# A change to a kernel

A Trainium2 kernel in Tile. Each change is traced through the code before it is run; then its result is given, and at the end why.

## The inputs

From the reference program:

~~~python
D_MODEL = 1024
BATCH = 1
SEQ = 256
DEPTH = 4
DEC_BATCH = 8
DEC_SEQ = 8
PAST_LEN = 2048
PAGE_SIZE = 128
F32 = jnp.float32
N_MIXERS = 4
N_META = 16
CHUNK = 128
EXPAND = 2
D_INNER = EXPAND * D_MODEL
NORM_EPS = 1e-6
L_LRU = (DEPTH + 3) // 4
L_S5 = (DEPTH + 2) // 4
L_RWKV = (DEPTH + 1) // 4
L_RET = DEPTH // 4
LRU_CONV_W = 4
LRU_BLOCKS = 16
LRU_BLOCK = D_INNER // LRU_BLOCKS
LRU_C = 8.0
S5_GROUP = 16
S5_GROUPS = D_INNER // S5_GROUP
S5_STATE = 64
RWKV_HEAD = 64
RWKV_HEADS = D_INNER // RWKV_HEAD
RWKV_DECAY_LORA = 64
RWKV_A_LORA = 64
RWKV_LN_EPS = 64e-5
RET_HEADS = 4
RET_DK = D_MODEL // RET_HEADS
RET_DV = D_INNER // RET_HEADS
ROPE_BASE = 10000.0
kernel_name = 'hybrid_lru_s5_rwkv7_retention_step'
~~~

## The kernel

This version passes the check below. Parts that the changes do not touch are left out, as marked.

~~~python
import itertools, math
from contextlib import ExitStack
import numpy as np
import concourse.bass as bass
import concourse.tile as tile
from concourse import mybir
from concourse._compat import with_exitstack
F32 = mybir.dt.float32
F32R = mybir.dt.float32r
AF = mybir.ActivationFunctionType
ALU = mybir.AluOpType
PSUM = bass.MemoryType.PSUM
DRAM = bass.MemoryType.DRAM
P = 128
# ... lines 15 to 18 left out
NS = 8
TS = 8
NSAM = NS * TS
NMETA = 16
NP = 272
N = NSAM + NP
EPS = 1e-6
LN_EPS = 64e-5
CB = 11
XP = NS * CB
XW = XP + 3 + NP
CW = XW - 3
NPAIR = 64
SN = 64
SC = 16
# ... lines 34 to 40 stand in the diff
NB = 384
HB = 32
LR_ = 64
NH = 4
DK = 256
DV = 512
# ... lines 47 to 67 left out
def layout(i):
    a = {}
    vec = Vecs()
    x = np.concatenate([i["x_sample"].reshape(NSAM, D), i["meta_tokens"], i["x_prompt"].reshape(-1, D)], axis=0)
# ... lines 72 to 83 left out
    vec.add("lam", part_cols(i["lru_lam"][0]))
# ... lines 85 to 92 left out
    def gn(t):
        return t.reshape(NPAIR, 2, SN).transpose(1, 2, 0).reshape(P, NPAIR)
    ldt = np.broadcast_to(i["s5_log_dt"][0][:, None], (2 * NPAIR, SN))
    a["l1_a"] = np.ascontiguousarray(np.stack([gn(ldt), gn(i["s5_a_re"][0]), gn(i["s5_a_im"][0])], axis=1))
    a["l1_b"] = np.ascontiguousarray(np.stack(
        [i[n][0].reshape(NPAIR, 2, SN, SC).transpose(1, 2, 0, 3).reshape(P, NPAIR, SC) for n in ("s5_b_re", "s5_b_im")], axis=2))
    a["l1_c"] = np.ascontiguousarray(np.stack(
        [i[n][0].reshape(NPAIR, 2, SC, SN).transpose(1, 3, 0, 2).reshape(P, NPAIR, SC) for n in ("s5_c_re", "s5_c_im")], axis=2))
    a["l1_d"] = np.ascontiguousarray(i["s5_d"][0].reshape(NPAIR, 2 * SC).T)
    a["l1_s"] = np.ascontiguousarray(np.stack(
        [i[n][0].reshape(NS, NPAIR, 2, SN).transpose(2, 3, 1, 0).reshape(P, NPAIR, NS) for n in ("state_s5_re", "state_s5_im")], axis=1))
# ... lines 104 to 122 left out
    same = np.tile((ti[:, None] // TS == ti[None] // TS).astype(np.float32), (1, 2))
    gm = np.stack([lower * same, lower, lower], axis=1)
    a["l2_gm"] = np.ascontiguousarray(np.concatenate([gm, gm], axis=0))
    bm = np.tile((ti[:, None] // TS == np.arange(NS)[None]).astype(np.float32), (2, 1))
    a["l2_bm"] = np.ascontiguousarray(np.concatenate([bm, np.tile(np.eye(2, dtype=np.float32), (P // 2, 1))], axis=1))
    keep = np.ones((P, N), np.float32)
    keep[:, 0:NSAM:TS] = 0.0
    keep[:, NSAM::CH] = 0.0
# ... lines 131 to 141 left out
def retention_consts():
    half = DK // 2
    inv = np.float32(10000.0) ** (-np.arange(half, dtype=np.float32) / np.float32(half))
    tok = np.concatenate([np.tile(np.arange(TS), NS), np.arange(NP)])
    seq = np.concatenate([np.repeat(np.arange(NS), TS), np.full(NP, NS)])
    pos = np.concatenate([PAST + tok[:NSAM], tok[NSAM:]]).astype(np.float32)
    ang = (pos[:, None] * inv[None]).astype(np.float32).T.astype(np.float64)
    cs = np.stack([np.cos(ang), np.sin(ang)], axis=1).astype(np.float32)
    mask = np.zeros((P, NH, NM), np.float32)
    dec = np.zeros((P, NH, 3), np.float32)
    qd = np.zeros((P, NH, NSAM), np.float32)
    for h, lg in enumerate(LOG_G):
        for (c0, n), o in zip(TILES, MOFF):
            keys, qs = np.arange(c0, c0 + n), np.arange(0 if c0 == 0 else c0, N)
            d = tok[None, qs] - tok[keys, None]
            ok = (seq[None, qs] == seq[keys, None]) & (d >= 0)
            mask[:n, h, o : o + len(qs)] = np.where(ok, np.exp(np.maximum(d, 0) * lg) / math.sqrt(DK), 0.0)
            last = np.where(seq[keys] < NS, TS - 1, NP - 1)
            dec[:n, h, MOFF.index(o)] = np.exp((last - tok[keys]) * lg) / math.sqrt(DK)
        qd[:, h] = np.exp((tok[:NSAM] + 1.0) * lg)[None]
    return np.ascontiguousarray(cs), mask, dec, qd
OUTS = [
# ... lines 164 to 166 left out
    ("s5", (P, 2, NPAIR, NS + 1)),
# ... lines 168 to 173 left out
def collect(r):
    y = r["y"].transpose(2, 1, 0).reshape(N, D)
    out = [y[NSAM + NMETA :].reshape(1, -1, D), y[:NSAM].reshape(NS, TS, D)]
    pr, sa = [], []
    def both(p, s):
        pr.append(p[None])
        sa.append(s[None])
    conv = r["lru_conv"].transpose(2, 3, 1, 0).reshape(NS + 1, 3, E)
    both(conv[NS:], conv[:NS])
    h = r["lru_h"].transpose(2, 1, 0).reshape(NS + 1, E)
    both(h[NS:], h[:NS])
    s5 = r["s5"].reshape(2, SN, 2, NPAIR, NS + 1).transpose(2, 4, 3, 0, 1).reshape(2, NS + 1, 2 * NPAIR, SN)
    both(s5[0, NS:], s5[0, :NS])
    both(s5[1, NS:], s5[1, :NS])
    sh = r["shift"].transpose(2, 1, 0).reshape(NS + 1, D)
    both(sh[NS:], sh[:NS])
    both(r["wkv_p"].reshape(2, HD, KE, HD).transpose(2, 0, 3, 1).reshape(1, 2 * KE, HD, HD),
         r["wkv_s"].reshape(2, HD, KE, NS, HD).transpose(3, 2, 0, 4, 1).reshape(NS, 2 * KE, HD, HD))
    both(r["ret_p"].transpose(0, 2, 1, 3).reshape(1, NH, DK, DV),
         r["ret_s"].transpose(1, 0, 3, 2, 4).reshape(NS, NH, DK, DV))
    return out + pr + sa
MUL, ADD, SUB = ALU.mult, ALU.add, ALU.subtract
# ... lines 196 to 225 left out
    def tile(self, shape, dtype, tag, name, bufs=None):
        return self.pool.tile(shape, dtype, tag=tag, name=name, bufs=self.n[tag])
def banks(k, **n):
# ... lines 229 to 231 left out
    k.ps = k.ps2 = Banks(k.psx.enter_context(k.tc.tile_pool(name="ps", bufs=1, space=PSUM)), n)
def make_ctx(ctx, tc, A, at):
    k = K()
    k.nc, k.tc, k.A = tc.nc, tc, A
# ... lines 236 to 248 left out
    nc.sync.dma_start(k.x[:, KD // 2 :], A["x"][:, KD // 2 :])
    nc.sync.dma_start(k.vec, A["vec"])
    nc.gpsimd.dma_start(k.ident, A["ident"])
    nc.gpsimd.memset(k.ones, 1.0)
    k.dram = ctx.enter_context(tc.tile_pool(name="dram", bufs=1, space=DRAM))
# ... lines 254 to 261 stand in the diff
            t = c.tile([P, 1], F32, name=f"b{len(k.cst)}")
            nc.gpsimd.memset(t, v)
            k.cst[v] = t
        return k.cst[v]
    k.bias = bias
# ... lines 267 to 273 left out
TABLES = {0: (AF.Exp, AF.Tanh), 3: (AF.Sqrt,), 5: (AF.Ln,), 6: (AF.Ln, AF.Exp), 9: (AF.Sin,), 18: (AF.Silu, AF.Tanh), 11: (AF.Gelu_apprx_tanh, AF.Tanh)}
def place_tables(nc):
    every = {f for s in TABLES.values() for f in s}
    for block in nc.main_func.blocks:
        ins = [i for i in block.instructions if i.engine == mybir.EngineType.Activation]
        uses = [(n, i.func) for n, i in enumerate(ins) if isinstance(i, mybir.InstActivation) and i.func in every]
        loads, have = {}, ()
        sets = {n: i.act_func_set_id for n, i in enumerate(ins) if isinstance(i, mybir.InstLoadActFuncSet)}
        at = 0
        for u, (n, f) in enumerate(uses):
# ... lines 284 to 286 left out
            if f in have:
                continue
            runs = {s: next((r for r, (_, g) in enumerate(uses[u:]) if g not in fs), len(uses)) for s, fs in TABLES.items()}
# ... lines 290 to 318 left out
def split_weight(k, st, eng=None, pool=None, bufs=2, tags=("whi", "wlo"), parts=None):
    hi, lo = parts or ((pool or k.wp).tile([P, 8, P], F32R, tag=t, name=t, bufs=bufs) for t in tags)
    hf, lf = (t.rearrange("p a b -> p (a b)")[:, : st.shape[1]] for t in (hi, lo))
    k.nc.scalar.copy(hf, st)
    n = st.shape[1]
    at = (0, 5 * n // 8, n) if eng == "both" else (0, n)
    for e, a, b in zip((k.nc.vector, k.nc.gpsimd) if eng == "both" else (eng or k.nc.vector,), at, at[1:]):
        e.tensor_tensor(lf[:, a:b], st[:, a:b], hf[:, a:b].bitcast(F32), op=ALU.subtract)
    return hi, lo
def weights_ahead(k, seq, first=1, place={}):
    raw = [load_weight(k, *seq[n][1:]) for n in range(2)]
    parts = []
    for n in range(len(seq)):
        if n + 2 < len(seq):
            raw.append(load_weight(k, *seq[n + 2][1:]))
        while len(parts) < min(n + 1 + (n >= first), len(seq)):
# ... lines 335 to 343 left out
        for _ in dense_steps(k, out, weight(k, w, m, b, n, eng=eng), xh, xl, b, n):
# ... lines 345 to 359 left out
def split(k, hi, lo, src, eng=None):
    k.nc.scalar.copy(hi, src)
    (eng or k.nc.vector).tensor_tensor(lo, src, hi.bitcast(F32), op=ALU.subtract)
def rstd_of(k, ms, scale, eps, name, load=True):
# ... lines 364 to 367 left out
    nc.scalar.activation(r, ms, AF.Ln, bias=k.bias(eps), scale=scale)
    nc.scalar.activation(r, r, AF.Exp, bias=0.0, scale=-0.5)
# ... lines 370 to 396 left out
    for j, _ in enumerate(pre_norm(k, l, pin)):
# ... lines 398 to 404 left out
        for _ in range(2 if j > 2 else 0):
# ... lines 406 to 408 left out
    for _ in behind:
# ... lines 410 to 472 left out
    nc.scalar.activation(ln, ms, AF.Ln, bias=k.bias(EPS), scale=1.0 / D)
    nc.scalar.activation(r, ln, AF.Exp, bias=0.0, scale=-0.5)
# ... lines 475 to 477 left out
        nc.scalar.activation(rr, ln, AF.Exp, bias=0.0, scale=-1.0)
# ... lines 479 to 483 left out
        for t, (src, f, kw) in zip((ln, ln, k.r), ((ms, AF.Relu, {}), (ln, AF.Ln, dict(bias=k.bias(EPS), scale=1.0 / D)), (ln, AF.Exp, dict(bias=0.0, scale=-0.5)))):
# ... lines 485 to 492 left out
    for eng, xs, zs, r_ in shares:
# ... lines 494 to 506 left out
def layer0(k, O, prep):
    nc, tc, A = k.nc, k.tc, k.A
# ... lines 509 to 511 left out
    for _ in pre_norm(k, 0):
        pass
    ws = k.ws
    with ExitStack() as ctx:
# ... lines 516 to 521 left out
        lam = V(k, "lam")
# ... lines 523 to 551 left out
        ab, bb, yh, yl = [], [], [], []
# ... lines 553 to 564 left out
        def conv(e_, u, pu):
            us = u[:, :XP].rearrange("p (b c) -> p b c", c=CB)
            nc.scalar.copy(us[:, :, 3:], seqs(pu[:, :NSAM]))
            nc.scalar.copy(u[:, XP + 3 :], pu[:, NSAM:])
            nc.gpsimd.tensor_copy(oc[:, e_, :NS], us[:, :, TS:])
            nc.gpsimd.tensor_copy(oc[:, e_, NS], u[:, XW - 3 :])
            xc = w2.tile([P, CW], F32, tag="xc", name="xc", bufs=LAG + 1)
            nc.scalar.activation(xc, u[:, :CW], AF.Identity, bias=V(k, "cb", e_), scale=V(k, "cw0", e_))
# ... lines 573 to 575 left out
        def gates(e_):
# ... lines 577 to 584 left out
            nc.scalar.activation(tr, pr, AF.Tanh, bias=hba[:, e_ : e_ + 1], scale=0.5)
            nc.scalar.activation(ti, pi, AF.Tanh, bias=hbx[:, e_ : e_ + 1], scale=0.5)
            ab.append(etile(f"a{e_}"))
            bb.append(etile(f"b{e_}"))
            nc.scalar.activation(ab[e_][:, 1:], tr, AF.Exp, bias=c4[:, e_ : e_ + 1], scale=c4[:, e_ : e_ + 1])
            nc.scalar.activation(tb[:, e_], tr, AF.Tanh, bias=c2[:, e_ : e_ + 1], scale=c2[:, e_ : e_ + 1])
            nc.vector.scalar_tensor_tensor(bb[e_][:, 1:], ti, 1.0, xc, op0=ALU.add, op1=ALU.mult)
            nc.vector.scalar_tensor_tensor(bb[e_][:, 1:], ab[e_][:, 1:], 1.0, bb[e_][:, 1:], op0=ALU.add, op1=ALU.mult)
            nc.gpsimd.memset(ab[e_][:, 0 : XP + 1 : CB], 0.0)
            yield
        for e_ in range(KE):
# ... lines 596 to 598 left out
            pu = k.ps.tile([P, 512], F32, tag="mm", name="pu")[:, :N]
            before = gates(e_ - LAG) if e_ >= LAG else iter(())
            for j, _ in enumerate(whole_steps(k, pu, next(ws), blocks(k.xn))):
# ... lines 602 to 605 left out
            conv(e_, us[e_], pu)
        pgs = [None] * KE
        def gate(e_, before=iter(())):
            pgs[e_] = k.ps.tile([P, 512], F32, tag="mm", name="pg")[:, :N]
            for j, _ in enumerate(whole_steps(k, pgs[e_], next(ws), blocks(k.xn))):
# ... lines 611 to 620 left out
        for j in range(4):
            tf = tb[:, 4 * j : 4 * j + 4].rearrange("p a b -> p (a b)")
            nc.scalar.activation(tf, tf, AF.Sqrt, bias=0.0, scale=0.25)
# ... lines 624 to 627 left out
        for e_ in range(KE):
            a_, b_ = ab[e_], bb[e_]
# ... lines 630 to 632 left out
            nc.gpsimd.tensor_copy(oh[:, e_, :NS], b_[:, TS : XP : CB])
# ... lines 634 to 637 left out
            hs = b_[:, 1 : 1 + XP].rearrange("p (b c) -> p b c", c=CB)[:, :, :TS]
            nc.vector.tensor_tensor(seqs(tg[:, :NSAM]), hs, seqs(tg[:, :NSAM]), op=ALU.mult)
            nc.vector.tensor_tensor(tg[:, NSAM:], b_[:, 1 + XP :], tg[:, NSAM:], op=ALU.mult)
# ... lines 641 to 643 left out
            if e_ + 4 < KE:
                gate(e_ + 4)
                continue
# ... lines 647 to 654 left out
        for _ in prep:
# ... lines 656 to 663 left out
def layer1_weights(k, pools):
    nc, tc, A = k.nc, k.tc, k.A
# ... lines 666 to 668 left out
    scratch = pe.tile([P, 2 * QP * P // NPAIR, NPAIR], F32, tag="vs", name="scratch")
    taken = [0]
    def small(name, n=1):
        taken[0] += n
        return scratch[:, taken[0] - 1] if n == 1 else scratch[:, taken[0] - n : taken[0]]
    def tt(o, a, b, op, eng=nc.vector):
        eng.tensor_tensor(o, a, b, op=op)
# ... lines 676 to 682 stand in the diff
    tt(mag, dt, are, MUL)
    nc.scalar.activation(mag, mag, AF.Exp, scale=0.25)
    tt(mag, mag, mag, MUL)
    tt(mag, mag, mag, MUL)
    tt(ang, dt, aim, MUL)
    lam = [None] + [small(f"lam{n}", 2) for n in range(1, 5)]
    magic = 1.5 * 2.0**23
    yield
    for n, (shift, off) in enumerate(((0.25, math.pi / 2), (0.0, 0.0))):
        kq, r = small(f"kq{n}"), small(f"rr{n}")
        nc.vector.tensor_scalar(kq, ang, 1.0 / (2 * math.pi), shift, op0=MUL, op1=ADD)
        nc.vector.tensor_scalar(kq, kq, magic, None, op0=ADD)
# ... lines 695 to 702 stand in the diff
        tt(t[2], xr, li, MUL, eng)
        tt(t[3], xi, lr, MUL, eng)
        for o in o_re:
            tt(o[0], o[1](t[0]), o[1](t[1]), SUB, eng)
        for o in o_im:
            tt(o[0], o[1](t[2]), o[1](t[3]), ADD, eng)
    one = lambda o: [(o, lambda x: x)]
    st = [small(f"st{n}") for n in range(4)]
# ... lines 711 to 718 stand in the diff
    l1m, den = small("l1m"), small("den")
    nc.vector.tensor_scalar(l1m, lam[1][:, 0], 1.0, None, op0=SUB)
    tt(den, are, are, MUL)
    tt(st[0], aim, aim, MUL)
    tt(den, den, st[0], ADD)
    nc.vector.reciprocal(den, den)
    tt(st[0], l1m, are, MUL)
    tt(st[1], lam[1][:, 1], aim, MUL)
    tt(st[0], st[0], st[1], ADD)
    tt(f[:, 0], st[0], den, MUL)
    tt(st[2], lam[1][:, 1], are, MUL)
    tt(st[3], l1m, aim, MUL)
    tt(st[2], st[2], st[3], SUB)
    tt(f[:, 1], st[2], den, MUL)
    yield
    G = pp.tile([P, 2, NPAIR, TC], F32, name="G")
    H = pp.tile([P, 2, NPAIR, TC], F32, name="H")
    nc.vector.tensor_copy(G[:, :, :, TC - 1], f)
    for s_ in range(TC - 1):
        cmul(one(G[:, 0, :, s_]), one(G[:, 1, :, s_]), lam[TC - 1 - s_][:, 0], lam[TC - 1 - s_][:, 1], f[:, 0], f[:, 1], st, nc.vector)
    for d_ in range(TC):
        nc.gpsimd.tensor_copy(H[:, :, :, d_], lam[d_ + 1])
    yield
    dcol = pp.tile([2 * SC, NPAIR], F32, name="dcol")
# ... lines 743 to 747 left out
    nc.gpsimd.dma_start(dK.rearrange("p (q a) b -> p q (a b)", a=QP),
                        bpad.rearrange("p a r g x -> p (a r g x)")[:, None].to_broadcast([P, NPAIR // QP, QP * SN]))
# ... lines 750 to 757 left out
    for q in range(NPAIR // QP):
        ps_ = slice(q * QP, (q + 1) * QP)
        b, c0 = bc_[q]
        if (q + 1) * QP < NPAIR:
            load(q + 1)
        c = pc.tile([P, QP, 2, 5, SC], F32, tag="c", name="c")
        vt = pc.tile([P, QP, 2, SC, TC], F32, tag="vt", name="vt")
        t = [pc.tile([P, QP, TC, SC], F32, tag=f"t{n}", name=f"t{n}") for n in range(2)]
        u = [pc.tile([P, QP, TC, SC], F32, tag=f"u{n}", name=f"u{n}") for n in range(2)]
        wide = [P, QP, TC, SC]
        def products(o, x, m, op, eng, t):
            tt(t[0], x[0][:, :, None].to_broadcast(wide), m[0][:, ps_, :, None].to_broadcast(wide), MUL, eng)
            tt(t[1], x[1][:, :, None].to_broadcast(wide), m[1][:, ps_, :, None].to_broadcast(wide), MUL, eng)
            tt(o, t[0], t[1], op, eng)
        products(vt[:, :, 0].rearrange("p q x s -> p q s x"), (b[:, :, 0], b[:, :, 1]), (G[:, 0], G[:, 1]), SUB, nc.vector, t)
        nc.gpsimd.tensor_scalar(c0[:, :, 1], c0[:, :, 1], -1.0, None, op0=MUL)
        nc.gpsimd.tensor_copy(c[:, :, :, 0], c0)
        products(c[:, :, 0, 1:], (c0[:, :, 0], c0[:, :, 1]), (H[:, 0], H[:, 1]), ADD, nc.gpsimd, u)
        yield
        products(vt[:, :, 1].rearrange("p q x s -> p q s x"), (b[:, :, 0], b[:, :, 1]), (G[:, 1], G[:, 0]), ADD, nc.vector, t)
        products(c[:, :, 1, 1:], (c0[:, :, 1], c0[:, :, 0]), (H[:, 0], H[:, 1]), SUB, nc.gpsimd, u)
# ... lines 779 to 785 left out
        for h in range(QP // 4):
# ... lines 787 to 789 left out
            nc.scalar.copy(vs[:, o0 + 4 * h : o0 + 4 * h + 4], pt.rearrange("p (a b) -> p a b", b=P))
            g = slice(h * SN, (h + 1) * SN)
            (nc.gpsimd.tensor_copy, nc.scalar.copy)[h](bpad[g, :, :, h, :], vt[g, :, :, :, TC - 1])
# ... lines 793 to 796 left out
        for j in range(QP):
            o = pk[: 2 * SC, j * SN : (j + 1) * SN]
            for ri in range(2):
                nc.tensor.matmul(o, bpad[:, j, ri].rearrange("p g x -> p (g x)"),
                                 c[:, j, ri, :4].rearrange("p d x -> p (d x)"), start=ri == 0, stop=ri == 1)
        nc.scalar.copy(kq, pk[: 2 * SC].rearrange("p (a b) -> p a b", b=SN))
        dd = pe.tile([2 * SC, QP, SC], F32, tag="dd", name="dd")
        tt(dd, eye[:, None, :].to_broadcast([2 * SC, QP, SC]), dcol[:, ps_, None].to_broadcast([2 * SC, QP, SC]), MUL, nc.gpsimd)
        tt(kq[:, :, :SC], kq[:, :, :SC], dd, ADD, nc.gpsimd)
        yield
        for gp in range(2):
            g = slice(gp * SN, (gp + 1) * SN)
            for ri in range(2):
                if o0 > 0:
                    nc.sync.dma_start(dV[g, (q - 1) * QP : (q + 1) * QP, ri], vs[ri * SN : (ri + 1) * SN, :, g])
        if k0 == 3 * QP:
            for gp in range(2):
                for s_ in range(TC):
                    r0, p4 = gp * SN + s_, slice((q - 3) * QP, (q + 1) * QP)
                    nc.sync.dma_start(dK[r0 : (gp + 1) * SN : TC, p4, s_ * SC :], ks[gp * SC : (gp + 1) * SC, :, : (TC - s_) * SC])
                    if s_ % 2:
                        yield
def layer1(k, O):
    nc, tc, A = k.nc, k.tc, k.A
# ... lines 821 to 826 left out
    pm = mid.enter_context(tc.tile_pool(name="l1mid", bufs=1))
    ws_in = weights_ahead(k, [("both" if m == 1 else None if 9 < m else nc.vector, A["l1_in"], m) for m in range(2 * KE)] +
                       [(nc.vector, A["l1_glu"], m) for m in range(2)], 2, {2: dict(pool=pm, bufs=1, tags=("Z2", "Z3"))})
# ... lines 830 to 836 left out
    def tt(o, a, b, op):
        nc.vector.tensor_tensor(o, a, b, op=op)
    du = dr.tile([NPAIR, 2 * SC, TC, NZ], F32, name="du")
    CP = 16
    dy = [dr.tile([TC, 2 * SC * CP, NC], F32, name=f"dy{n}") for n in range(NPAIR // CP)]
    sg = keep.tile([P, KE, N], F32, name="l1sg")
    hgb = keep.tile([P, KE], F32, name="hgb")
# ... lines 844 to 905 stand in the diff
            nc.sync.dma_start(vw, dV[:, q0 : q0 + 4])
            for ri in range(2):
                pv = k.ps2.tile([P, 512], F32, tag="aux", name="pv")[:, : 4 * NZ]
# ... lines 909 to 915 stand in the diff
    def back(p0):
        nc.scalar.dma_start(U[:, p0 : p0 + 4 * EB], du[p0 : p0 + 4 * EB].rearrange("q x s c -> (x s) q c"))
    k.nc = nc = InOrder(tc.nc, tc, ("tensor", "gpsimd", "scalar"))
    todo = {}
# ... lines 920 to 932 left out
            k.xn = k.xpool.enter_context(tc.tile_pool(name="xn1", bufs=1, side="right")).tile([P, KD, N], F32, name="x_n1")
            for j in range(KD):
                nc.vector.scalar_tensor_tensor(k.xn[:, j], k.x[:, j], V(k, "pre1", j), k.r, op0=MUL, op1=MUL)
        return whole_steps(k, out, w, blocks(k.xn))
# ... lines 937 to 956 stand in the diff
            for at, js in enumerate(((2, 6), (2, 6), (2, 6), (1, 4, 7))):
                todo.setdefault(e_ + 4 + at, {}).update((j, g) for j in js)
    def gate(e_, step):
        pg = k.ps.tile([P, 512], F32, tag="mm", name="pg1")[:, :N]
        for j, _ in enumerate(products(pg, next(ws_in), KE + e_)):
# ... lines 962 to 964 left out
        else:
            nc.scalar.activation(steps(sg[:, e_]), by_chunk(pg), AF.Tanh, scale=0.5)
            nc.vector.scalar_tensor_tensor(steps(sg[:, e_]), steps(sg[:, e_]), 1.0, by_chunk(pg), op0=ADD, op1=MUL)
    NQ = NPAIR // CP
    ws = []
    def load(q):
        ow = ot.tile([P, 4, 2, SN], F32, tag="ow", name="ow", bufs=5)
        tw = ot.tile([P, 4, SN], F32, tag="tw", name="tw")
        nc.sync.dma_start(ow, dO[:, q * 4 : (q + 1) * 4])
        nc.sync.dma_start(tw, dK[:, q * 4 : (q + 1) * 4])
        ws.append((ow, tw))
    def outputs(q):
        ys = w2.tile([P, CP * NC], F32, tag="ys", name="ys").rearrange("p (a c) -> p a c", c=NC)
        for h in range(CP // 4):
            py = k.ps2.tile([P, 512], F32, tag="aux", name="py")[:, : 4 * NZ]
            p0 = q * CP + 4 * h
            if p0 // 4 + 2 < NPAIR // 4:
# ... lines 982 to 998 stand in the diff
                eng = nc.sync
                eng.dma_start(dy[q][s_].rearrange("(q g x) c -> g x q c", g=2, x=SC)[gp], ys[r0 : r0 + SC])
    load(0)
    load(1)
    work = [outputs(q) for q in range(NQ)]
    def step(n):
        for _ in range(n):
            while work and next(work[0], work) is work:
# ... lines 1007 to 1026 left out
        for _ in y:
            pass
    k.xpool.close()
    nc.gpsimd.dma_start(O["s5"], so)
# ... lines 1031 to 1044 left out
    for e_ in range(KE + 1):
# ... lines 1046 to 1057 left out
        for m, o in enumerate(first):
# ... lines 1059 to 1065 left out
    for e_ in range(KE):
# ... lines 1067 to 1072 left out
        nc.scalar.activation(tg, pz, AF.Tanh, bias=hgb[:, e_ : e_ + 1], scale=0.5)
        nc.vector.scalar_tensor_tensor(sg[:, e_], tg, 1.0, sg[:, e_], op0=ADD, op1=MUL)
# ... lines 1075 to 1078 left out
def layer2(k, O):
    nc, tc, A = k.nc, k.tc, k.A
# ... lines 1081 to 1098 left out
    nc.vector.tensor_scalar(om, V(k, "r_k_a"), -1.0, 1.0, op0=MUL, op1=ADD)
    ss = [slice(0, HD), slice(HD, P)]
# ... lines 1101 to 1143 left out
    pw = ph.enter_context(tc.tile_pool(name="l2p1w", bufs=1))
    pb = ph.enter_context(tc.tile_pool(name="l2p1b", bufs=1))
# ... lines 1146 to 1148 left out
    kk, kp, cp, em, sa = (pb.tile([P, NB], F32, name=n) for n in ("kk", "kp", "cp", "em", "sa"))
    names = (("w", 1, AF.Tanh), ("a", 4, AF.Identity))
    w1 = il.tile([P, 2 * HB * HB], F32, tag="LT", name="w1s").rearrange("p (g j s r) -> p g j s r", j=KD, s=2, r=LR_)
    for s_, (n, mu, _) in enumerate(names):
# ... lines 1153 to 1157 left out
        for n, _, _ in names:
# ... lines 1159 to 1194 left out
    def invert(n):
        rows = slice(n * P, (n + 1) * P)
        LT = il.tile([P, 2 * HB * HB], F32, tag="LT", name="LT").rearrange("p (r k c) -> p r k c", k=2, c=HB)
        L, T = LT[:, :, 0], LT[:, :, 1]
# ... lines 1199 to 1213 left out
        nc.scalar.activation(L, L, AF.Copy, scale=half[:, :1])
        nc.sync.dma_start(dZ.rearrange("p u g j r c -> (p u g j) (r c)")[rows], LT.rearrange("p r k c -> p (r k c)"))
    def chain(p, pk_, pw_, pa_, pr_):
        ar, bk = AR[p % NF], BK[p % NF]
        def tl(name, bufs=1):
            return pw.tile([P, N], F32, tag=name, name=name, bufs=bufs)
# ... lines 1220 to 1224 left out
        nc.scalar.activation(lw, lw, AF.Ln, bias=1.0)
# ... lines 1226 to 1235 left out
        nc.scalar.activation(sg_, sg_, AF.Ln, bias=1.0)
# ... lines 1237 to 1311 left out
    for s_, (n, _, act) in enumerate(names):
# ... lines 1313 to 1321 left out
    for _ in product:
# ... lines 1323 to 1371 left out
        for j, _ in enumerate(made if n else range(KD)):
# ... lines 1373 to 1391 left out
    for _ in lane:
# ... lines 1393 to 1405 left out
    fx = right.enter_context(tc.tile_pool(name="l2fx", bufs=1, side="right"))
    NIN = 3
# ... lines 1408 to 1413 left out
    rw = twp.enter_context(tc.tile_pool(name="l2rw", bufs=NIN, side="right"))
    tw = twp.enter_context(tc.tile_pool(name="l2tw", bufs=2, side="right"))
    yh, yl = [None] * KE, [None] * KE
    st = {}
    def load(p):
# ... lines 1419 to 1421 left out
        s.P = rw.tile([P, NB + CH + N], F32, tag="P", name="Pr", bufs=NIN + 1)
        s.L = rw.tile([P, NU, HB], F32, tag="L", name="L21", bufs=2)
        s.Z = rw.tile([P, NU, CH], F32, tag="Z", name="Zr", bufs=NIN + 1)
# ... lines 1425 to 1442 left out
    def before(p, x=None):
# ... lines 1444 to 1449 left out
        ab = Ab[p % 2]
        for hp in range(2):
            nc.gpsimd.tensor_copy(ab[ss[hp], :, hp], s.A0[ss[hp]].rearrange("p w (b t) -> p b w t", t=TS))
        for _ in range(3):
# ... lines 1454 to 1475 left out
        for _ in range(3):
# ... lines 1477 to 1498 left out
    def recur(p):
# ... lines 1500 to 1503 left out
        for u in range(NU):
# ... lines 1505 to 1511 left out
            if u > 1:
                py = [s.Y[h, u * CH : (u + 1) * CH] for h in ss]
# ... lines 1514 to 1539 left out
            py = [s.Y[h, u * CH : (u + 1) * CH] for h in ss]
# ... lines 1541 to 1548 left out
        for _ in range(NT - 3 * NU):
# ... lines 1550 to 1566 left out
    def after(p):
        s = st.pop(p)
        def halves(tag):
            return [tw.tile([P, N], F32R, tag=tag + t, name=tag + t, bufs=1) for t in "hl"]
# ... lines 1571 to 1579 left out
        pm = k.ps.tile([P, 512], F32, tag="ln", name="pm")[:, :N]
        nc.tensor.matmul(pm, less, cl, start=True, stop=False)
        nc.tensor.matmul(pm, less, ch, start=False, stop=True)
# ... lines 1583 to 1636 left out
    for i, (w, p, xh, xl) in enumerate(items):
# ... lines 1638 to 1647 left out
        lane, turns = (lanes[0], (1, 2)) if i < 11 else (lanes[1], (0, int(i == 12)))
        for _ in range(turns[0]):
# ... lines 1650 to 1654 left out
        for j, _ in enumerate(dense_steps(k, out, parts[i], xh, xl)):
            if j % 4 == 3 and steps_ and next(steps_[0], steps_) is steps_:
                steps_.pop(0)
        for _ in range(turns[1]):
# ... lines 1659 to 1661 left out
        for _ in g:
# ... lines 1663 to 1722 left out
    for i, _ in enumerate(after(KE - 1)):
# ... lines 1724 to 1726 left out
        for _ in range(PLAN["tail"][i]):
# ... lines 1728 to 1733 left out
        for _ in g:
            pass
    for j in range(2):
        for _ in dense_steps(k, pz[3], W[KE + 6 + j], yh, yl, 8 * j):
# ... lines 1738 to 1746 left out
def layer3(k, O):
    nc, tc, A = k.nc, k.tc, k.A
# ... lines 1749 to 1751 left out
    dKS = dr.tile([NH, NSAM, 4, DK], F32, name="dKS")
    dVS = dr.tile([NH, NSAM, 4, DV], F32, name="dVS")
    ep = ctx.enter_context(tc.tile_pool(name="l3e", bufs=1))
    yh = [ep.tile([P, N], F32R, name=f"y3h{e}") for e in range(KE)]
    yl = [ep.tile([P, N], F32R, name=f"y3l{e}") for e in range(KE)]
    mid = ExitStack()
    fx = mid.enter_context(tc.tile_pool(name="l3fx", bufs=1))
    hw = mid.enter_context(tc.tile_pool(name="l3hw", bufs=2))
    h1 = mid.enter_context(tc.tile_pool(name="l3h1", bufs=1))
# ... lines 1761 to 1767 stand in the diff
    cs = fx.tile([P, 2, N], F32, name="cs3")
    dec = fx.tile([P, NH, 3], F32, name="dec")
    qd = fx.tile([P, NH, NSAM], F32, name="qd")
    nc.sync.dma_start(cs, A["l3_cs"])
    nc.sync.dma_start(dec, A["l3_dec"])
    nc.sync.dma_start(qd, A["l3_qd"])
    prs = [k.ps.tile([P, 512], F32, tag="mm", name="pr3")[:, :N] for _ in range(2)]
    first, third = weight(k, A["l3_k"], 0), load_weight(k, A["l3_q"], 0)
    staggered(k, 3, lambda x: dense_steps(k, prs[0], first, *x), lambda x: dense_steps(k, prs[1], weight(k, A["l3_k"], 1, eng="both"), *x))
    xh, xl = blocks_of(k)
    given = [(prs.pop(0), None), (prs.pop(0), None), (None, split_weight(k, third, pool=h1, bufs=1, tags=("po", "VS")))]
    def roped(w, h, o, eng):
        t = [h1.tile([P, N], F32, tag=f"ro{n}", name=f"ro{n}") for n in range(2)]
        for n in range(2):
# ... lines 1782 to 1788 left out
            if n == 1:
                eng.tensor_tensor(o[:, 0], o[:, 0], t[0], op=SUB)
                eng.tensor_tensor(o[:, 1], o[:, 1], t[1], op=ADD)
            yield
    def halves(name, shape, src, eng=None):
        out = [hw.tile(shape, F32R, tag=name + t, name=name + t, bufs=1) for t in "hl"]
        split(k, *out, src, eng)
# ... lines 1796 to 1800 left out
    def keys(h):
# ... lines 1802 to 1806 left out
        return kr, krs, q, halves("qs", [P, 2, N], q)
# ... lines 1808 to 1817 left out
    def run(g, n=None):
        while n != 0:
# ... lines 1820 to 1824 left out
    states, begun, rest = {}, [], []
    def load(i):
        if i not in states and i < NH * NS:
            states[i] = sp.tile([P, 2, DV], F32, tag="s3", name="s3")
            nc.sync.dma_start(states[i], A["l3_s"][i // NS, i % NS])
    def normed(h, ts, acc, sq):
        ms = k.ps.tile([P, 512], F32, tag=("y0", "aux")[h + 1 == NH], name="ms3")[:, :N]
        for e, t in enumerate((acc, sq)):
# ... lines 1833 to 1836 left out
            nc.gpsimd.tensor_tensor(ts[e], ts[e], r, op=MUL)
            split(k, yh[m], yl[m], ts[e])
    nxt, vw = run(keys(0)), None
    for h in range(NH):
        kr, krs, q, qp = nxt
# ... lines 1842 to 1848 stand in the diff
            for d in range(2):
                nc.tensor.transpose(pt[:w, d * P : (d + 1) * P], kr[:, d, c0 : c0 + w], k.ident)
            t = k.sm.tile([P, N], F32, tag="xn", name="kwt")[:w, :DK]
            nc.vector.tensor_scalar(t, pt[:w], dec[:w, h, n : n + 1], None, op0=MUL)
            split(k, kw[:w, n, 0], kw[:w, n, 1], t, nc.gpsimd)
        pv = [k.ps.tile([P, DV], F32, tag="Y", name=f"pv3{n}") for n in range(3)]
        for c in range(KD // 2):
# ... lines 1856 to 1859 left out
            else:
# ... lines 1861 to 1864 left out
                ms = slice(MOFF[n], MOFF[n] + N - c0)
# ... lines 1866 to 1873 left out
            for j in range(2):
                kk = 2 * c + j
                first, last = kk == 0, kk == KD - 1
                for n, (c0, w) in enumerate(TILES):
                    t = slice(c0, c0 + w)
                    nc.tensor.matmul(pv[n][:w], xh[kk][:, t], lo[:, j], start=first, stop=False)
                    nc.tensor.matmul(pv[n][:w], xl[kk][:, t], hi[:, j], start=False, stop=False)
                    nc.tensor.matmul(pv[n][:w], xh[kk][:, t], hi[:, j], start=False, stop=last)
# ... lines 1882 to 1884 left out
        for n, (c0, w) in enumerate(TILES):
            split(k, v[:w, n, 0], v[:w, n, 1], pv[n][:w])
        VS = h1.tile([P, 2, DV], F32R, tag="VS", name="VS")
        nc.gpsimd.dma_start(dKS[h].rearrange("t (r s) c -> t r (s c)", s=2),
                            kw[:NSAM, 0].bitcast(F32).rearrange("t s c -> t (s c)")[:, None].to_broadcast([NSAM, 2, 2 * DK]))
        for s_ in range(2):
            nc.gpsimd.dma_start(dVS[h, :, 2 * s_ : 2 * s_ + 2], v[:NSAM, 0, s_].bitcast(F32)[:, None].to_broadcast([NSAM, 2, DV]))
# ... lines 1892 to 1895 left out
        for e in range(4):
            for n, (c0, w) in enumerate(TILES):
                three(pY[e][:, c0:], [v[:w, n, t, e * P : (e + 1) * P] for t in range(2)], [t[:w, MOFF[n] : MOFF[n] + N - c0] for t in sc], n == 0, False)
        po = h1.tile([P, 2, DV], F32, tag="po", name="po")
        for d in range(2):
            pp = k.ps.tile([P, DV], F32, tag=("y0", "aux")[d], name="pp")
            for n, (c0, w) in enumerate(TILES):
                r = slice(NSAM, w) if n == 0 else slice(0, w)
                three(pp, [kw[r, n, t, d * P : (d + 1) * P] for t in range(2)], [v[r, n, t] for t in range(2)], n == 0, n == 2)
            nc.scalar.copy(po[:, d], pp)
        nc.gpsimd.dma_start(O["ret_p"][h], po)
        gg, kg = gates(h), keys(h + 1) if h + 1 < NH else iter(())
        def read(b):
# ... lines 1909 to 1915 stand in the diff
            if b + LA < NS:
                load(i + LA)
            if b + 1 < NS:
                read(b + 1)
            s = states.pop(i)
            for d in range(2):
                pn = k.ps.tile([P, DV], F32, tag="aux", name="pn")
                nc.tensor.matmul(pn, KS[:, b, d * P : (d + 1) * P], VS[:, b // 4], start=True, stop=True)
                nc.vector.scalar_tensor_tensor(s[:, d], s[:, d], math.exp(TS * LOG_G[h]), pn, op0=MUL, op1=ADD)
            nc.gpsimd.dma_start(O["ret_s"][h, b], s)
            if b + 2 == NS:
                y0 = h1.tile([P, 2, DV], F32, tag="po", name="y0")[:QW, 0]
                nc.scalar.copy(y0, read.py0)
            if b == NS - 1:
# ... lines 1930 to 1935 left out
                for e in range(4):
                    sq = k.sm.tile([P, N], F32, tag="sq", name="sq") if e else acc
                    nc.scalar.square(sq, pY[e])
                    if 0 < e < 3:
                        (nc.vector if h + 1 == NH else nc.gpsimd).tensor_tensor(acc, acc, sq, op=ADD)
# ... lines 1941 to 1955 left out
            if b + 2 == NS:
                for e in range(4):
                    nc.tensor.matmul(pY[e][:, :NSAM], y0[:, e * P : (e + 1) * P], k.ident[:QW, :NSAM], start=False, stop=True)
# ... lines 1959 to 1983 left out
def build(ctx, tc, A, O, at, layers=4):
    k = make_ctx(ctx, tc, A, at)
    with ExitStack() as pre:
        pools = [pre.enter_context(tc.tile_pool(name=f"l1pre{n}", bufs=b)) for n, b in enumerate((1, 1, 1))]
# ... lines 1988 to 2007 left out
~~~

## The check

Each version is built for the chip and then run in the instruction-level simulator with its race detector on. The run must end, and the outputs must be finite and agree with the reference within bounds. A version can fail by a data race, a semaphore race, a deadlock, NaN or inf, wrong values, a read of memory that it has not written, or a refusal by the build. The simulator fills memory that was never written with NaN and refuses most reads of bytes that still belong to an earlier tile. Tile gives a tile its slot at its first write; tiles of one tag take their slots in the order in which the code first writes them, while other ready work may be reordered; a deadlock over slots is found when the kernel is built. The race detector takes semaphore waits and drains, with what follows from them, as order. Queue order serves between TensorE's matmuls and transposes, except in the row-tile case below; on another engine it does not order a compute instruction's write after an earlier compute instruction's read, whatever the distance. It also counts as data races, when nothing orders them, two engines on one PSUM bank and 32-partition quadrant, reads included; two matmuls from different row tiles of one tiling mode into one bank and quadrant; and two Pool instructions in which different Q7 cores both read or both write the same 16 partitions, the cores being counted from each operand's start partition. A wait on an engine's compute instruction covers its earlier compute instructions. Most reads of SBUF or PSUM bytes last written under another tensor's name are refused, padding included.

## Change 1, to the kernel above

~~~diff
--- before.py
+++ after.py
@@ -34,7 +34,7 @@
 TC = 4
 NC = N // TC
 NCP = NP // TC
-NZ = 3 * NS + NCP
+NZ = 2 * NS + NCP
 HD = 64
 CH = 64
 NU = 6
@@ -254,8 +254,9 @@
     k.dV = k.dram.tile([P, NPAIR, 2, SN], F32, name="dV")
     k.dO = k.dram.tile([P, NPAIR, 2, SN], F32, name="dO")
     k.dK = k.dram.tile([P, NPAIR, SN], F32, name="dK")
-    k.LR = c.tile([P, 2, NPAIR], F32, name="LR")
+    k.LR = c.tile([P, NPAIR], F32, name="LR")
     k.LI = c.tile([P, 2, NPAIR], F32, name="LI")
+    k.UW = c.tile([P, 3, NPAIR], F32, name="UW")
     k.cst = {}
     def bias(v):
         if v not in k.cst:
@@ -676,7 +677,7 @@
     a3 = small("a3", 3)
     nc.sync.dma_start(a3, A["l1_a"])
     are, aim = a3[:, 1], a3[:, 2]
-    dt, mag, ang = small("dt"), small("mag"), small("ang")
+    dt, ang, mag = small("dt"), small("ang"), k.UW[:, 2]
     nc.scalar.activation(dt, a3[:, 0], AF.Exp, scale=1.0 / 64)
     for _ in range(6):
         tt(dt, dt, dt, MUL)
@@ -695,8 +696,8 @@
         nc.vector.tensor_scalar(kq, kq, magic, None, op0=SUB)
         nc.vector.scalar_tensor_tensor(r, kq, -6.28125, ang, op0=MUL, op1=ADD)
         nc.vector.scalar_tensor_tensor(r, kq, -(2 * math.pi - 6.28125), r, op0=MUL, op1=ADD)
-        nc.scalar.activation(r, r, AF.Sin, bias=k.bias(off))
-        tt(lam[1][:, n], mag, r, MUL)
+        nc.scalar.activation(k.UW[:, n], r, AF.Sin, bias=k.bias(off))
+        tt(lam[1][:, n], mag, k.UW[:, n], MUL)
     def cmul(o_re, o_im, xr, xi, lr, li, t, eng):
         tt(t[0], xr, lr, MUL, eng)
         tt(t[1], xi, li, MUL, eng)
@@ -711,8 +712,7 @@
     for n, (x_, y_) in ((2, (1, 1)), (3, (2, 1)), (4, (2, 2))):
         cmul(one(lam[n][:, 0]), one(lam[n][:, 1]), lam[x_][:, 0], lam[x_][:, 1], lam[y_][:, 0], lam[y_][:, 1], st, nc.vector)
     LR, LI = k.LR, k.LI
-    nc.vector.tensor_copy(LR[:, 0], lam[4][:, 0])
-    nc.vector.tensor_copy(LR[:, 1], lam[4][:, 0])
+    nc.vector.tensor_copy(LR, lam[4][:, 0])
     nc.vector.tensor_scalar(LI[:, 0], lam[4][:, 1], -1.0, None, op0=MUL)
     nc.vector.tensor_copy(LI[:, 1], lam[4][:, 1])
     f = small("f", 2)
@@ -844,62 +844,102 @@
     nc.vector.tensor_scalar(hgb, V(k, "glub"), 0.5, None, op0=ALU.mult)
     so = keep.tile([P, 2, NPAIR, NS + 1], F32, name="so")
     U = pm.tile([P, NPAIR, NZ], F32, name="U")
-    Z = [pm.tile([P, 2, NPAIR // 4, NZ + 1], F32, tag=f"Z{h}", name=f"Z{h}") for h in range(4)]
-    s0 = pm.tile([P, 2, NPAIR, NS], F32, name="s0")
-    nc.sync.dma_start(s0, A["l1_s"])
+    NG = NCP // 4
+    Z = [pm.tile([P, 4, 2, NPAIR // 4, NG + 1], F32, tag=f"Z{h}", name=f"Z{h}") for h in range(4)]
+    ZS = [pm.tile([P, 2, 2, NPAIR // 4, NS], F32, name=f"ZS{h}") for h in range(4)]
     EB = 4
     HP = NPAIR // 4
+    for h in range(4):
+        nc.sync.dma_start(ZS[h][:, 0], A["l1_s"][:, :, h * HP : (h + 1) * HP])
     groups = [slice(gp * SN, (gp + 1) * SN) for gp in range(2)]
     few, many = (0, 0, 0, 1, 0, 0, 0, 0), (0, 1, 0, 1, 0, 1, 0, 0)
     DUE = [(0,) * 8] * 2 + [many, few] * 5 + [many] * 4
     ot = mid.enter_context(tc.tile_pool(name="l1t", bufs=4))
-    ta_, tb2 = (pm.tile([P, 2, HP, (NZ - 3 * NS) // 4], F32, name=f"scan_{n}") for n in "ab")
-    L = pm.tile([P, 6, 3, NPAIR], F32, name="lams")
-    LR, LI = {1: k.LR[:, 0]}, {1: k.LI}
+    ta_, tb2 = (pm.tile([P, 2, HP, NG], F32, name=f"scan_{n}") for n in "ab")
+    L = pm.tile([P, 2, 3, NPAIR], F32, name="lams")
+    LR, LI = {1: k.LR}, {1: k.LI}
+    CS = pm.tile([P, 2, NPAIR, NG], F32, name="turns")
+    RD = pm.tile([P, HP, NG], F32, name="decays")
+    nc.gpsimd.memset(RD[:, :, 0], 0.0)
     def powers():
-        tt = nc.gpsimd.tensor_tensor
+        tt = nc.vector.tensor_tensor
         both = lambda x: x[:, None, :].to_broadcast([P, 2, NPAIR])
-        for n, (m, by) in enumerate(((2, 1), (3, 1), (4, 1), (8, 4), (12, 4), (16, 4))):
+        for n, m in enumerate((2, 3)):
             LR[m], LI[m] = L[:, n, 0], L[:, n, 1:]
             t = [x.rearrange("p a b c -> p (a b c)")[:, : 2 * NPAIR].rearrange("p (r q) -> p r q", r=2) for x in (ta_, tb2)]
-            tt(t[0][:, 0], LR[m - by], LR[by], op=MUL)
-            tt(t[1][:, 0], LI[m - by][:, 0], LI[by][:, 0], op=MUL)
+            tt(t[0][:, 0], LR[m - 1], LR[1], op=MUL)
+            tt(t[1][:, 0], LI[m - 1][:, 0], LI[1][:, 0], op=MUL)
             tt(LR[m], t[0][:, 0], t[1][:, 0], op=SUB)
-            tt(t[0], both(LR[m - by]), LI[by], op=MUL)
-            tt(t[1], LI[m - by], both(LR[by]), op=MUL)
+            tt(t[0], both(LR[m - 1]), LI[1], op=MUL)
+            tt(t[1], LI[m - 1], both(LR[1]), op=MUL)
             tt(LI[m], t[0], t[1], op=ADD)
+            yield
+        w, r = k.UW[:, :2], k.UW[:, 2]
+        c, s_ = w[:, 0], w[:, 1]
+        t, t1 = (x.rearrange("p a b c -> p (a b c)")[:, : 2 * NPAIR].rearrange("p (r q) -> p r q", r=2) for x in (ta_, tb2))
+        def unit():
+            tt(t, w, w, op=MUL)
+            tt(t[:, 0], t[:, 0], t[:, 1], op=ADD)
+            nc.vector.tensor_scalar(t[:, 0], t[:, 0], -0.5, 1.5, op0=MUL, op1=ADD)
+            tt(w, w, both(t[:, 0]), op=MUL)
+        unit()
+        for _ in range(4):
+            tt(t, w, w, op=MUL)
+            nc.vector.scalar_tensor_tensor(s_, s_, 2.0, c, op0=MUL, op1=MUL)
+            tt(c, t[:, 0], t[:, 1], op=SUB)
+            tt(r, r, r, op=MUL)
+            yield
+        unit()
+        nc.gpsimd.memset(CS[:, 0, :, 0], 1.0)
+        nc.gpsimd.memset(CS[:, 1, :, 0], 0.0)
+        nc.gpsimd.tensor_copy(CS[:, :, :, 1], w)
+        yield
+        m = 1
+        while m < NG - 1:
+            n = min(m, NG - 1 - m)
+            x = CS[:, :, :, 1 : 1 + n]
+            wm = [CS[:, i, :, m, None].to_broadcast([P, NPAIR, n]) for i in range(2)]
+            t, t1 = (t_.rearrange("p a b c -> p (a b c)")[:, : NPAIR * n].rearrange("p (q n) -> p q n", n=n) for t_ in (ta_, tb2))
+            for o, (i, j), op in ((0, (0, 1), SUB), (1, (1, 0), ADD)):
+                tt(t, x[:, 0], wm[i], op=MUL)
+                tt(t1, x[:, 1], wm[j], op=MUL)
+                tt(CS[:, o, :, m + 1 : m + 1 + n], t, t1, op=op)
+            m += n
             yield
     def scan(h):
         hs = slice(h * HP, (h + 1) * HP)
-        sa, Zh = s0[:, :, hs], Z[h]
+        zs = [ZS[h][:, j] for j in range(2)] + [so[:, :, hs, :NS]]
+        nc.gpsimd.tensor_copy(RD[:, :, 1:], k.UW[:, 2, hs, None].to_broadcast([P, HP, NG - 1]))
+        zp = [Z[h][:, j + 1, :, :, :NG] for j in range(3)] + [Z[h][:, 0, :, :, 1:]]
         def advance(dst, src, n, by=1):
             lr = LR[by][:, None, hs, None].to_broadcast([P, 2, HP, n])
             li = LI[by][:, :, hs, None].to_broadcast([P, 2, HP, n])
-            ta, tb_ = (t[:, :, :, :n] for t in (ta_, tb2))
-            tt(ta, Zh[:, :, :, src], lr, MUL)
-            tt(tb_, Zh[:, ::-1, :, src], li, MUL)
+            ta, tb_ = (t.rearrange("p a b c -> p (a b c)")[:, : 2 * HP * n].rearrange("p (a b c) -> p a b c", a=2, b=HP) for t in (ta_, tb2))
+            tt(ta, src, lr, MUL)
+            tt(tb_, src[:, ::-1], li, MUL)
             tt(ta, ta, tb_, ADD)
-            tt(Zh[:, :, :, dst], Zh[:, :, :, dst], ta, ADD)
-        nc.vector.tensor_copy(Zh[:, :, :, 0 : 3 * NS : 3], sa)
-        advance(slice(1, 3 * NS, 3), slice(0, 3 * NS, 3), NS)
-        advance(slice(2, 3 * NS, 3), slice(1, 3 * NS, 3), NS)
-        b0, ng = 3 * NS, (NZ - 3 * NS) // 4
-        for j in range(2, 5):
-            advance(slice(b0 + j, NZ + 1, 4), slice(b0 + j - 1, NZ + 1, 4), ng)
-        n4 = ng // 4
-        for j in range(2, 5):
-            advance(slice(b0 + 4 * j, b0 + 16 * n4 + 1, 16), slice(b0 + 4 * j - 4, b0 + 16 * n4, 16), n4, 4)
-        for g in range(1, n4):
-            advance(slice(b0 + 16 * g + 16, b0 + 16 * g + 17), slice(b0 + 16 * g, b0 + 16 * g + 1), 1, 16)
-        for j in range(1, 4):
-            advance(slice(b0 + 16 + 4 * j, b0 + 16 * n4, 16), slice(b0 + 16, b0 + 16 * n4, 16), n4 - 1, 4 * j)
-        for g in range(4 * n4, ng):
-            advance(slice(b0 + 4 * g + 4, b0 + 4 * g + 5), slice(b0 + 4 * g, b0 + 4 * g + 1), 1, 4)
-        src = slice(b0 + 4, NZ, 4)
-        for j in range(1, 4):
-            advance(slice(b0 + 4 + j, NZ + 1, 4), src, ng - 1, j)
-        nc.vector.tensor_copy(so[:, :, hs, :NS], Zh[:, :, :, 2 : 3 * NS : 3])
-        nc.vector.tensor_copy(so[:, :, hs, NS], Zh[:, :, :, NZ])
+            tt(dst, dst, ta, ADD)
+        for j in range(2):
+            advance(zs[j + 1], zs[j], NS)
+        for j in range(3):
+            advance(zp[j + 1], zp[j], NG)
+        C, S = (CS[:, i, None, hs].to_broadcast([P, 2, HP, NG]) for i in range(2))
+        e = zp[3]
+        tt(ta_, e, C, MUL)
+        tt(tb2, e[:, ::-1], S, MUL)
+        tt(ta_[:, 0], ta_[:, 0], tb2[:, 0], ADD)
+        tt(ta_[:, 1], ta_[:, 1], tb2[:, 1], SUB)
+        d = RD.rearrange("p q g -> p (q g)")
+        for i in range(2):
+            x = ta_[:, i].rearrange("p q g -> p (q g)")
+            nc.vector.tensor_tensor_scan(tb2[:, i].rearrange("p q g -> p (q g)"), d, x, 0.0, op0=MUL, op1=ADD)
+        tt(e, tb2, C, MUL)
+        tt(ta_, tb2[:, ::-1], S, MUL)
+        tt(e[:, 0], e[:, 0], ta_[:, 0], SUB)
+        tt(e[:, 1], e[:, 1], ta_[:, 1], ADD)
+        for j in range(3):
+            advance(zp[j][:, :, :, 1:], e[:, :, :, : NG - 1], NG - 1, j + 1)
+        nc.gpsimd.tensor_copy(so[:, :, hs, NS], e[:, :, :, NG - 1])
     def states(p0):
         for q0 in range(p0, p0 + 4 * EB, 4):
             vw = ot.tile([P, 4, 2, SN], F32, tag="ow", name="vw", bufs=5)
@@ -909,7 +949,13 @@
                 for j in range(4):
                     for g in groups:
                         nc.tensor.matmul(pv[g, j * NZ : (j + 1) * NZ], vw[g, j, ri], U[g, q0 + j], start=True, stop=True)
-                nc.scalar.copy(Z[q0 // HP][:, ri, q0 % HP : q0 % HP + 4, 1:], pv.rearrange("p (a b) -> p a b", b=NZ))
+                pv = pv.rearrange("p (a b) -> p a b", b=NZ)
+                h, qs = q0 // HP, slice(q0 % HP, q0 % HP + 4)
+                nc.scalar.copy(ZS[h][:, 1, ri, qs], pv[:, :, :NS])
+                nc.scalar.copy(so[:, ri, q0 : q0 + 4, :NS], pv[:, :, NS : 2 * NS])
+                own = pv[:, :, 2 * NS :].rearrange("p a (j g) -> p a j g", j=4)
+                nc.scalar.copy(Z[h][:, 1:, ri, qs, :NG].rearrange("p j a g -> p a j g"), own[:, :, :3])
+                nc.scalar.copy(Z[h][:, 0, ri, qs, 1:], own[:, :, 3])
                 yield
         if (p0 + 4 * EB) % HP == 0:
             scan(p0 // HP)
@@ -937,20 +983,19 @@
     pw = powers()
     for e_ in range(KE):
         if e_ > 1:
-            next(pw, None)
+            for _ in range(2):
+                next(pw, None)
             nc = k.nc
         if e_ == 3:
-            for t in Z:
-                nc.gpsimd.memset(t[:, :, :, 0], 0.0)
+            for h in range(4):
+                nc.gpsimd.memset(Z[h][:, 0, :, :, 0], 0.0)
         pu = pus[e_] if e_ < 2 else k.ps.tile([P, 512], F32, tag="mm", name="pu1")[:, :N]
         step = between(e_)
         for j, _ in enumerate(() if e_ < 2 else products(pu, third if e_ == 2 else next(ws_in), e_)):
             step(j)
         u = w2.tile([P, CP * NC], F32, tag="ys", name="u1")[:, : TC * NZ].rearrange("p (s c) -> p s c", s=TC)
-        nc.gpsimd.memset(u[:, :, 2 : 3 * NS : 3], 0.0)
-        nc.scalar.copy(u[:, :, : 3 * NS].rearrange("p s (b h) -> p b h s", h=3)[:, :, :2, :],
-                       pu[:, :NSAM].rearrange("p (b h s) -> p b h s", h=2, s=TC))
-        nc.scalar.copy(u[:, :, 3 * NS :].rearrange("p s q -> p q s"), pu[:, NSAM:].rearrange("p (q s) -> p q s", s=TC))
+        nc.scalar.copy(u[:, :, : 2 * NS].rearrange("p s (h b) -> p b h s", h=2), pu[:, :NSAM].rearrange("p (b h s) -> p b h s", h=2, s=TC))
+        nc.scalar.copy(u[:, :, 2 * NS :].rearrange("p s (j g) -> p g j s", j=4), pu[:, NSAM:].rearrange("p (g j s) -> p g j s", j=4, s=TC))
         nc.scalar.dma_start(du[4 * e_ : 4 * e_ + 4].rearrange("q x s c -> (q x) (s c)"), u.rearrange("p s c -> p (s c)"))
         if e_ % EB == EB - 1:
             g = states(4 * (e_ + 1 - EB))
@@ -982,17 +1027,21 @@
                 load(p0 // 4 + 2)
             ow, tw = ws[p0 // 4]
             for j in range(4):
-                z = Z[p0 // HP][:, :, p0 % HP + j, :NZ]
-                for n, (w, x) in enumerate(((tw[:, j], U[:, p0 + j]), (ow[:, j, 0], z[:, 0]), (ow[:, j, 1], z[:, 1]))):
+                q_ = p0 % HP + j
+                for n, w in enumerate((tw[:, j], ow[:, j, 0], ow[:, j, 1])):
                     for g in groups:
-                        nc.tensor.matmul(py[g, j * NZ : (j + 1) * NZ], w[g], x[g], start=n == 0, stop=n == 2)
+                        o = py[g, j * NZ : (j + 1) * NZ]
+                        if n == 0:
+                            nc.tensor.matmul(o, w[g], U[g, p0 + j], start=True, stop=False)
+                            continue
+                        nc.tensor.matmul(o[:, : 2 * NS].rearrange("p (h b) -> p h b", h=2), w[g], ZS[p0 // HP][g, :, n - 1, q_], start=False, stop=False)
+                        nc.tensor.matmul(o[:, 2 * NS :].rearrange("p (j g) -> p j g", j=4), w[g], Z[p0 // HP][g, :, n - 1, q_, :NG], start=False, stop=n == 2)
                 if j % 2:
                     yield
             pv = py.rearrange("p (a c) -> p a c", c=NZ)
             yv = ys[:, 4 * h : 4 * h + 4]
-            nc.scalar.copy(yv[:, :, : 2 * NS].rearrange("p a (b h) -> p a b h", h=2),
-                           pv[:, :, : 3 * NS].rearrange("p a (b h) -> p a b h", h=3)[:, :, :, :2])
-            nc.scalar.copy(yv[:, :, 2 * NS :], pv[:, :, 3 * NS :])
+            nc.scalar.copy(yv[:, :, : 2 * NS].rearrange("p a (b h) -> p a h b", h=2), pv[:, :, : 2 * NS].rearrange("p a (h b) -> p a h b", h=2))
+            nc.scalar.copy(yv[:, :, 2 * NS :].rearrange("p a (g j) -> p a j g", j=4), pv[:, :, 2 * NS :].rearrange("p a (j g) -> p a j g", j=4))
         for gp in range(2):
             for s_ in range(TC):
                 r0 = gp * SN + s_ * SC
@@ -1761,7 +1810,7 @@
     sp = mid.enter_context(tc.tile_pool(name="l3s", bufs=LA + 2))
     banks(k, mm=2, Y=4, aux=1, y0=1)
     QW = NSAM + TS
-    qs = fx.tile([P, 2, NS * (QW + TS)], F32, name="qs")
+    qs = fx.tile([P, 2, NS * QW], F32, name="qs")
     KS = fx.tile([P, NS, DK], F32R, name="KS")
     nc.gpsimd.memset(qs, 0.0)
     nc.gpsimd.memset(KS.bitcast(F32), 0.0)
@@ -1842,7 +1891,7 @@
         mask = hw.tile([P, NM], F32, tag="mask", name="mask", bufs=1)
         nc.sync.dma_start(mask, A["l3_mask"][:, h])
         for d in range(2):
-            nc.gpsimd.tensor_tensor(qs[:, d].rearrange("p (b c) -> p b c", c=QW + TS)[:, :, :TS], *(t.rearrange("p (b c) -> p b c", c=TS) for t in (q[:, d, :NSAM], qd[:, h])), op=MUL)
+            nc.gpsimd.tensor_tensor(qs[:, d].rearrange("p (b c) -> p b c", c=QW)[:, :, :TS], *(t.rearrange("p (b c) -> p b c", c=TS) for t in (q[:, d, :NSAM], qd[:, h])), op=MUL)
         kw = hw.tile([P, 3, 2, DK], F32R, tag="kw", name="kw", bufs=1)
         for n, (c0, w) in enumerate(TILES):
             pt = k.ps.tile([P, 512], F32, tag=("aux", "y0")[n % 2], name="pkt")[:, :DK]
@@ -1909,7 +1958,7 @@
             if b == 0:
                 read.py0 = k.ps.tile([P, DV], F32, tag="y0", name="py0")[:QW]
             for d in range(2):
-                nc.tensor.matmul(read.py0, qs[:, d, b * QW : (b + 1) * QW], states[h * NS + b][:, d], start=b + d == 0, stop=b + d == NS)
+                nc.tensor.matmul(read.py0, qs[:, d, b * NSAM : b * NSAM + QW], states[h * NS + b][:, d], start=b + d == 0, stop=b + d == NS)
         read(0)
         for b in range(NS):
             i = h * NS + b
~~~

### Trace

1. Hunks in order.
 - NZ becomes 2·8+68 = 84.
 - k.LR shrinks to [P,64], and k.UW [P,3,64] is new.
 - mag moves into UW[:,2], and the Sin output into UW[:,0:2].
 - LR gets a single copy.
 - Z becomes [P,4,2,16,18] per h. ZS, CS and RD are new, s0 goes, and L has 2 entries.
 - powers and scan are rewritten.
 - The state evacuation in states changes.
 - The powers pacing, the Z memset and the u layout change.
 - The output matmuls and ys copies change.
 - Layer 3's qs stride goes from 80 to 72, and its read window step from 72 to 64.

2. Do the counts fit? N = 336, NC = 84, NZ = 84 and 4·NZ = 336 fp32, which lies inside one 512-word bank. NG = 68/4 = 17. u takes 4·84 = 336 of 1344 words. In l1mid, old Z+s0+U+L is 47616+4096+23552+4608 = 79872 bytes. New Z+ZS+U+L+CS+RD is 36864+8192+21504+1536+8704+1088 = 77888. UW and LR add 512 elsewhere. Space does not grow in that pool.

3. UW: mag is written by `nc.scalar.activation(mag, mag, AF.Exp, scale=0.25)`, whose input the preceding `tt(mag, dt, are, MUL)` wrote. n=0 has off = pi/2, so UW[:,0] is the cosine and UW[:,1] the sine. `lam[1][:, n]` uses mag times that. All three rows are written before layer 1 squares them, and mag is read for lam[1] before then.

4. powers: L entries 0 and 1 give lam4² and lam4³. Four squarings turn w and r into 16th powers. t is taken from w before `s_` changes, and c = t0−t1 follows, so the doubling is right. One group is 4 chunks of 4 tokens, hence 16 steps. CS: m = 1, 2, 4, 8, each with n = m, ending at m = 16 = NG−1. The last write covers 9..16 and reads 1..8 and 8. Scratch needs 64·8 = 512 of 544 words. The yields number 2+4+1+4 = 11. Two per e_ from e_ = 2 reach ten at e_ = 6 and finish at e_ = 7. The states generator made at e_ = 3 is queued for `e_ + 4 + at`, at the earliest 7, and its scan comes at its end, so CS and UW[:,2] are ready in program order.

5. scan arithmetic: `advance(zp[j + 1], zp[j], NG)` gives local group ends in Z[0][1:]. Multiplying by the conjugate gives re·C+im·S and im·C−re·S, as the ADD and SUB lines do. RD[:,:,0] = 0 restarts the recurrence at each of the 16 pairs of the 272-element scan. Rotating back gives hr·C−hi·S and hi·C+hr·S. Then the `advance(zp[j][:, :, :, 1:], ...)` calls add lam4^(j+1) times the preceding group's end. For the samples, ZS[0] is the initial state, ZS[1] the state after chunk 0 and so the end. These agree with the recurrence.

6. u layout: sample columns (h b) and prompt columns (j g) come from pu's (b h s) and (g j s). 16+68 = 84 fills every column, so the removed memset leaves no hole.

7. State evacuation. pv is [P,4,84] in order (a, column).
 - `ZS[h][:, 1, ri, qs]` is [P,4,8], and the source `pv[:, :, :NS]` is [P,4,8].
 - `so[:, ri, q0 : q0 + 4, :NS]` matches as well.
 - `own = ...rearrange("p a (j g) -> p a j g", j=4)` is [P,4,4,17], so `own[:, :, :3]` is [P, a=4, j=3, g=17].
 - The destination is `Z[h][:, 1:, ri, qs, :NG]`, which has dims P, j = 3, a = 4, g = 17.

 Does the rearrange exchange a and j? It reads `.rearrange("p j a g -> p j a g")`, the identity. The destination stays [P,3,4,17] against a source of [P,4,3,17].

8. Could this be harmless? Both hold 204 elements per partition. If streamed by count, run 1 of the source (a=0, j=1) lands in destination run 1 (j=0, a=1), which is another pair's slot. Run 3 (a=1, j=0) lands in (j=1, a=0). Only some runs, such as 0 and 11, stay in place. The chunk contributions of 4 pairs would be mixed, so y and the prompt s5 state would be wrong. No later line undoes it: the output matmul reads `Z[p0 // HP][g, :, n - 1, q_, :NG]` with j and q_ in their proper places. The fourth copy, `Z[h][:, 0, ri, qs, 1:]` from `own[:, :, 3]`, is [P,4,17] on both sides.

9. Refused or run? The Trainium skill does not say whether an elementwise copy must have equal operand shapes. The code's own lines point one way. `pt.rearrange("p (a b) -> p a b", b=P)` in the vs copy and `pk[: 2 * SC].rearrange("p (a b) -> p a b", b=SN)` in the kq copy do not change element order, and would be idle if only counts mattered. split_weight likewise flattens hi to st's shape. Every other printed copy has equal shapes. A shape check when the instruction is built is thus the more likely first stop, and wrong values the other.

10. Output matmuls: n=0 with start=True covers all 84 columns for that j. The two narrower accumulations then find their written bits set on the same quadrants. The next j's start clears bits in the bank but not data, and the earlier j is complete, in keeping with the Trainium skill's PSUM page. Its PSUM page also says `last_mm` has no effect on hardware, so on the chip the sample columns lacking stop lose nothing. Groups g = 0..63 and 64..127 write different quadrants. The ys copies restore (b h) and (g j) with equal shapes, [P,4,2,8] and [P,4,4,17].

11. Layer 3: data of sample c is at 72c..72c+7, and the window is 64b..64b+71. Sample b sits at row 8b. Sample b+1 would begin at row 8b+72, outside. Sample b−1 ends at 8b−64, which is at most 0. The last window ends at 520 of 576. The window holds only its own sample.

12. Weighing: all else traced closes. The identity rearrange is certain on every schedule and is met while the program is built, so no run can avoid it. The forecast is a refusal over shapes [128,3,4,17] and [128,4,3,17]. Should the builder compare only counts, scrambled states and wrong values follow.

Verdict before the run: the build refuses it (chance of passing: 4 in 100).

### Result

The version passed the check. It also gave the right result on a Trainium2 chip.

## Why change 1 passed

A near version read memory that it had not written, or went out of bounds:

~~~text
RuntimeError: Attempt to read data for sbuf tensor turns_2601 (id: 413) accessed memory that's potentially conflicting with
  - b9_945 (line 552, id: 174)
  - yh7_1645 (line 552, id: 287)
  - yl13_1817 (line 552, id: 314)
~~~

From that version to this one:

~~~diff
--- before.py
+++ after.py
@@ -984,5 +984,6 @@
     for e_ in range(KE):
         if e_ > 1:
-            next(pw, None)
+            for _ in range(2):
+                next(pw, None)
             nc = k.nc
         if e_ == 3:
@@ -1034,5 +1035,5 @@
                             nc.tensor.matmul(o, w[g], U[g, p0 + j], start=True, stop=False)
                             continue
-                        nc.tensor.matmul(o[:, : 2 * NS].rearrange("p (h b) -> p h b", h=2), w[g], ZS[p0 // HP][g, :, n - 1, q_], start=False, stop=n == 2)
+                        nc.tensor.matmul(o[:, : 2 * NS].rearrange("p (h b) -> p h b", h=2), w[g], ZS[p0 // HP][g, :, n - 1, q_], start=False, stop=False)
                         nc.tensor.matmul(o[:, 2 * NS :].rearrange("p (j g) -> p j g", j=4), w[g], Z[p0 // HP][g, :, n - 1, q_, :NG], start=False, stop=n == 2)
                 if j % 2:
~~~

Vector's scan reads all 17 slots of `CS`, which `powers` fills in stages, and the issue point of each stage decides whether those slots are written first.

`powers` has 2 + 4 + 1 + 4 = 11 yields. The generator made at `e_ == 3` is stepped at `e_` 7 to 10: `((2, 6), (2, 6), (2, 6), (1, 4, 7))` gives nine steps. Eight end at the yields of `states`; the ninth, at `e_` 10, runs `scan(0)`.

With one `next(pw, None)` per `e_` from 2, nine calls precede that scan. Seven reach the end of the initial `CS` writes, and the m = 1 and m = 2 rounds give slots 2 to 4. Slots 5 to 16 are unwritten when `tt(ta_, e, C, MUL)` reads them.

The near run's message fits: the read of `turns` meets bytes of `b9`, `yh7` and `yl13`, tiles of other names. It does not name the reading instruction; the first product with `C` is likely.

`for _ in range(2):` brings ten calls by `e_` 6 and the eleventh at `e_` 7, so every slot is written before `scan(0)`.

The rule comes from the check and the message: most reads of SBUF or PSUM bytes last written under another tensor's name are refused. Tile orders a read after writes already issued and cannot supply one issued later.

The trace in hindsight. Step 7 went wrong. It reports the destination's rearrange as `.rearrange("p j a g -> p j a g")`, an identity. The printed line is `Z[h][:, 1:, ri, qs, :NG].rearrange("p j a g -> p a j g")`, which turns [128,3,4,17] into [128,4,3,17], the shape of `own[:, :, :3]`. Rereading that line in the diff would have closed the question.

Step 8's scrambled pairs and step 9's refusal rest on the misquotation and fall with it; so does the finding in step 12, whose "certain on every schedule" was claimed of a line that is not there. Step 8 also miscounts within its own supposition: in a destination of [3,4,17] run 3 is (j=0, a=3), not (j=1, a=0), which is run 4.

Step 4 had visited the real risk and closed it correctly: 11 yields, done at `e_` 7. It gave 7 as the earliest step of the generator and put the scan at its end without naming the `e_`, which the nine listed steps make 10. That margin is larger than the step showed, and it is what the near version's single call per `e_` still failed to meet.

To carry over. When a table is filled by a generator advanced between other work, count the `next` calls issued before its first reader against the yields needed to fill it. Copy a rearrange string from the code letter by letter before resting a shape mismatch on it.
